# A change to a kernel

A Trainium2 kernel in raw Bass. Each change is traced through the code before it is run; then its result is given, and at the end why.

## The inputs

From the reference program:

~~~python
D_MODEL = 1024
BATCH = 1
SEQ = 256
DEPTH = 2
CHUNK = 64
N_EVEN = (DEPTH + 1) // 2
N_ODD = DEPTH // 2
EPS = 1e-6
ROPE_THETA = 10000.0
GM_GROUPS = 4
GM_GROUP_DIM = 128
GM_WIDTH = GM_GROUPS * GM_GROUP_DIM
GM_BLOCK = 128
MLA_HEADS = 8
MLA_Q_RANK = 384
MLA_KV_RANK = 256
MLA_NOPE = 64
MLA_ROPE = 32
MLA_V = 64
MLA_QK = MLA_NOPE + MLA_ROPE
ATTN_BLOCK = 128
EVEN_IN = 2 * GM_WIDTH + MLA_Q_RANK + MLA_KV_RANK + MLA_ROPE
EVEN_MIX = GM_WIDTH + MLA_HEADS * MLA_V
RET_HEADS = 4
RET_QK = 256
RET_V = 512
ODD_IN = 2 * RET_HEADS * RET_QK + 2 * RET_HEADS * RET_V
ODD_MIX = RET_HEADS * RET_V
D_FF = -(-8 * D_MODEL // (3 * 256)) * 256
D_FF_2 = 4096
LN_EPS = 1e-5
NORM_EPS = 1e-6
H_A = 4
DK_A = 128
DV_A = 128
CONV_K = 4
A_QK = H_A * DK_A
A_V = H_A * DV_A
H_B = 4
D_B = 128
B_PREV = 8
REL_CLIP = 128
B_W = H_B * D_B
H_C = 8
HKV_C = 2
G_C = H_C // HKV_C
D_C = 64
WINDOW = 128
C_PREV = WINDOW // CHUNK
C_Q = H_C * D_C
C_KV = HKV_C * D_C
N_BRANCH = 3
D_IN = sum(IN_SPLITS)
def setup_inputs(seed=0):
    out = dict(first_inputs(seed))
    for name, value in second_inputs(seed + 1).items():
        if name != "x":
            out[name + "_2"] = value
    return out
def setup_inputs(seed=0):
    import zlib
    import numpy as np
    out = dict(_drawn_inputs(seed))
    spreads = {}
    factors = {'mla_q_a_norm': 4.038,
     'mla_kv_a_norm': 2.821,
     'mla_k_norm': 3.88,
     'b_in_2': 8.0,
     'a_log_2': 4.578,
     'gdn_norm_g_2': 43.766,
     'rel_bias_2': 29.594,
     'sinks_2': 186.88,
     'b_gate_2': 8.0,
     'dt_bias_2': 2.832,
     'w_br_c_2': 2.714}
    for name, (base, spread) in spreads.items():
        noise = np.random.default_rng([zlib.crc32(name.encode()), seed]).standard_normal(out[name].shape)
        drawn = base * np.exp(spread * noise) if base else spread * noise
        out[name] = jnp.asarray(drawn.astype(out[name].dtype))
    for name, factor in factors.items():
        out[name] = (out[name] * factor).astype(out[name].dtype)
    return out
~~~

## The kernel

This version passes the check below. Parts that the changes do not touch are left out, as marked.

~~~python
from contextlib import ExitStack
import concourse.bass as bass
from concourse import mybir
import numpy as np
F32 = mybir.dt.float32
F32R = mybir.dt.float32r
U8 = mybir.dt.uint8
ALU = mybir.AluOpType
ACT = mybir.ActivationFunctionType
AX = mybir.AxisListType.X
NRAW, NHL, CW = 6, 5, 1024
ALPHA = float(4.0 ** 0.25)
# ... lines 13 to 33 left out
BLK = 16
# ... lines 35 to 45 left out
    for half in range(2):
# ... lines 47 to 74 left out
def chunk_of(ins, name, i):
    if name[:2] in ("fd", "sd"):
        per = 3 if name[0] == "f" else 4
        c = i % per * CW
        return ins[name][i // per, :, c:c + width(name, i)]
    if name in ("mw_v0", "mw_v1"):
# ... lines 81 to 86 stand in the diff
    def __init__(self, h, plan):
        self.h, self.n, self.plan, self.at = h, 0, plan, {}
    def up(self, *key, by=1):
        self.n += by
        assert key not in self.at, key
        self.at[key] = self.n
        return by
    def of(self, *key):
        return 1 if self.plan is None else self.plan[key]
# ... lines 96 to 98 left out
    def wait_ge(self, sig, *key):
        v = sig.of(*key)
        if self.seen.get(sig, 0) < v:
            self.seen[sig] = v
            self.e.wait_ge(sig.h, v)
# ... lines 104 to 156 left out
def lay_memory(nc, ctx, plan):
# ... lines 158 to 160 left out
    m.raw = sb("raw", [128, NRAW, CW])
# ... lines 162 to 165 left out
    m.xh, m.xl = m.xx[:, :, 0, :], m.xx[:, :, 1, :]
# ... lines 167 to 172 left out
    m.R = sb("R", [128, 2, 256])
    m.pk = sb("pk", [128, NPACK])
    m.cst = sb("cst", [128, 768])
    m.lvm = sb("lvm", [128, 5, 128], U8)
    m.rowc = sb("rowc", [128, 704])
    m.epsc = sb("epsc", [128, 5])
    junk = sb("junk", [128, 2])
    m.junk, m.junk0 = junk[:, 0:1], junk[:, 1:2]
# ... lines 181 to 194 left out
    m.ps = [ctx.enter_context(nc.psum_tensor(f"ps{i}", [128, 512], F32)) for i in range(8)]
    m.ident, m.ones = m.cst[:, 0:128], m.cst[:, 128:256]
    m.Ucum, m.nSU, m.NEGU = m.cst[:, 256:384], m.cst[:, 384:512], m.cst[:, 512:640]
    m.own16 = m.cst[:, 640:768]
    m.sqs = [m.t1[:, 0:2, :], m.t1[:, 2:4, :], m.t2[:, 0:2, :], m.t2[:, 2:4, :]]
    m.t8 = [m.t1[:, i, :] for i in range(4)] + [m.t2[:, i, :] for i in range(4)]
    c = Carve(arena, nar)
    m.xtm = c.get(2, 1024)
    m.sqt = arena[:, 0:2048]
    m.eRT = c.get(2)
    m.lat = c.get(5, 256)
# ... lines 206 to 224 left out
    m.negd, m.st, m.sm, m.nr, m.zf = c.get(384), c.get(5, 8), c.get(28, 8), c.get(2, 8), c.get(4, 256)
# ... lines 226 to 235 left out
    m.pr = [v[:, i, :] for v in (m.pre, wide[0], wide[1]) for i in range(4)]
    m.mo_bank = [2, 3, 4, 5, 0, 1, 6, 7]
    m.bq8 = m.rowc[:, ROWC:ROWC + 4]
    m.mgs = m.sqs
# ... lines 240 to 246 stand in the diff
    return m
SIGNALS = [
    "set",
    "whi",
    "wlo",
    "gemm",
    "trx",
    "stat",
    "xadd",
    "xsq",
# ... lines 257 to 312 left out
def tensor_program(e, m):
    w = Waits(e)
    s = m.sig
    ps = m.ps
# ... lines 317 to 319 left out
    xh, xl, h1, h2 = m.xh, m.xl, m.h1, m.h2
    def take(b, *readers):
        for sig, *key in free[b]:
            w.wait_ge(s[sig], *key)
        free[b] = list(readers)
        return ps[b]
# ... lines 326 to 345 left out
    def gemm_fm(name, i, out, ah, al, st=None):
        wh, wl = weights(name, i)
        for k in range(8):
            if st is not None:
                w.wait_ge(s["xlo"], st, k)
            c = k * 128
            t = mm3(out, wh[:, c:c + 128], wl[:, c:c + 128], ah[:, k, :], al[:, k, :], k == 0, k == 7)
        t.then_inc(s["gemm"].h, s["gemm"].up(name, i))
# ... lines 354 to 359 left out
    def gemm_first(st, specs, wide=False, a=m.xx):
        wv = []
        for k in range(8):
            w.wait_ge(s["xlo"], st, k)
            for n, (name, i, out) in enumerate(specs):
                if k == 0:
                    wv.append(weights(name, i))
                wh, wl = wv[n]
                c = k * 128
                if wide:
                    t = mm2(out, wh[:, c:c + 128], wl[:, c:c + 128], a[:, k], k == 0)
                else:
                    t = mm3(out, wh[:, c:c + 128], wl[:, c:c + 128], a[:, k, 0, :], a[:, k, 1, :], k == 0, k == 7)
                if k == 7:
                    t.then_inc(s["gemm"].h, s["gemm"].up(name, i))
    def gemm_tm(name, i0, outs, ah, al, K, kper, n, after=None, st=None):
# ... lines 376 to 391 left out
    def gemm_acc(name, i, ah, al, k, first, readers, half=None):
# ... lines 393 to 412 left out
    def rms_stats(st, RT=False, last=1, bank=7):
# ... lines 414 to 431 left out
    def layer_norm(st):
# ... lines 433 to 438 left out
        w.wait_ge(s["xadd"], st, 7)
        mm(b[:, 0:256], m.onm, m.x[:, 7, :], start=False, stop=True).then_inc(s["stat"].h, s["stat"].up(st, "mean"))
        w.wait_ge(s["xsq"], st, 7)
# ... lines 442 to 463 left out
            tile(n, 7).then_inc(s["gemm"].h, s["gemm"].up(*keys[n]))
# ... lines 465 to 469 left out
    def ffn(st, wg, wu, wd, nt, kind, then, ln, at=0):
# ... lines 471 to 510 left out
    def attend(tag, nh, qf, kf, vf, S, PT, bks, put, ready, go, vready=()):
        for h0 in range(0, nh, 4):
# ... lines 513 to 522 left out
            for i in range(4):
# ... lines 524 to 527 left out
                for j in range(3):
                    t = e.transpose(b[:, j * 128:j * 128 + 128], S[:, i, j * 128:j * 128 + 128], m.ident)
# ... lines 530 to 533 left out
            for i in range(4):
# ... lines 535 to 537 left out
                pt, v = PT[:, i, :], vf(h)
                mm(o, v[0], pt[:, 0:256], start=True, stop=False)
                mm(o[:, 128:256], v[1], pt[:, 256:384], start=False, stop=True).then_inc(
                    s["aps"].h, s["aps"].up("pv", tag, h))
# ... lines 542 to 550 stand in the diff
        wh, wl = weights("ew_pe", 0)
        b = take(5, ("edve", "kpf"))
        for k in range(8):
            c = slice(k * 32, k * 32 + 32)
            mm(b[0:32, :], wh[:, c], m.xx[:, k].rearrange("p a b -> p (a b)"), start=k == 0, stop=False)
            t = mm(b[0:32, 0:256], wl[:, c], xh[:, k, :], start=False, stop=True)
        t.then_inc(s["gemm"].h, s["gemm"].up("ew_pe", 0))
        bv = [take(6 + tt, ("eact", "v", tt)) for tt in range(2)]
        def value(c):
            wh, wl = weights("ew_v", c)
            for kk in range(2):
                k, cols = 2 * c + kk, slice(kk * 512, kk * 512 + 512)
                for tt in range(2):
                    sl = slice(tt * 128, tt * 128 + 128)
                    mm(bv[tt][:, :], xh[:, k, sl], wh[:, cols], start=k == 0, stop=False)
                    mm(bv[tt][:, :], xl[:, k, sl], wh[:, cols], start=False, stop=False)
                    t = mm(bv[tt][:, :], xh[:, k, sl], wl[:, cols], start=False, stop=k == 7)
            t.then_inc(s["gemm"].h, s["gemm"].up("ew_v", c))
        value(0)
        w.wait_ge(s["edve"], "kpf")
        b = take(5, ("edve", "kpe"))
        for tt in range(2):
            t = e.transpose(b[:, tt * 32:tt * 32 + 32], m.twk[0:32, 0, tt * 128:tt * 128 + 128], m.ident[0:32, 0:32])
        t.then_inc(s["eps"].h, s["eps"].up("kpe"))
# ... lines 575 to 580 stand in the diff
                t = mm(b[:, col:col + 1], m.sq[:, k, tt * 128:tt * 128 + 128], m.ones[:, 0:1])
        t.then_inc(s["esum"].h, s["esum"].up("rr"))
        w.wait_ge(s["gmw"], "in")
        b = take(3, ("eact", "gwT"))
        for g in range(4):
            t = e.transpose(b[:, g * 128:g * 128 + 128], m.gw[:, g, :], m.ident)
# ... lines 587 to 703 left out
    def hybrid(l):
# ... lines 705 to 900 left out
        side.finish()
        st = f"t{l}"
        gemm_first(f"g{l}", [(f"mw_o{l}", n, take(m.mo_bank[n], ("xadd", st, n))[:, 0:256]) for n in range(3)], a=m.mx)
        for n in range(3, 8):
            gemm_fm(f"mw_o{l}", n, take(m.mo_bank[n], ("xadd", st, n))[:, 0:256], m.mx[:, :, 0, :], m.mx[:, :, 1, :])
# ... lines 906 to 920 stand in the diff
    ffn("f1", "fg1", "fu1", "fd1", 22, "rms", "s00", False)
    for l in range(2):
        ffn(f"s0{l}", f"sg0{l}", f"su0{l}", f"sd0{l}", 32, "ln" if l else "plain", f"m{l}", True)
        hybrid(l)
        ffn(f"t{l}", f"sg1{l}", f"su1{l}", f"sd1{l}", 32, "ln", "s01" if l == 0 else "end", True, at=1)
    layer_norm("end")
    for hf in range(2):
        w.wait_ge(s["fin"], 4 * hf + 3)
        for tt in range(2):
            b = take(4 + tt * 2 + hf)
            for k in range(4):
                t = e.transpose(b[:, k * 128:k * 128 + 128], m.x[:, hf * 4 + k, tt * 128:tt * 128 + 128], m.ident)
            t.then_inc(s["trx"].h, s["trx"].up("out", hf, tt))
def scalar_program(e, m):
    w = Waits(e)
    s = m.sig
    ps = m.ps
    side = Sides()
    done = [0, 0]
    x, xh, h1, h2, R = m.x, m.xh, m.h1, m.h2, m.R
    def pk(name, i=0, n=1):
        return m.pk[:, OFF[name] + i:OFF[name] + i + n]
    def four(b):
        return ps[b][:, :].rearrange("p (a b) -> p a b", b=128)
    def two(b):
        return ps[b][:, :].rearrange("p (a b) -> p a b", b=256)
    def upper(c):
        cw = width(*ORDER[c])
        w.wait_ge(s[f"raw{c % NRAW}"], c)
        if c >= NHL:
            w.wait_ge(s["gemm"], *ORDER[c - NHL])
        e.activation(m.whi[:, c % NHL, 0:cw], m.raw[:, c % NRAW, 0:cw], ACT.Copy).then_inc(s["whi"].h, s["whi"].up(c))
    def chunk(n=1):
        while done[1] < min(done[0] + NHL, len(ORDER)):
            upper(done[1])
            done[1] += 1
        done[0] += n
    def prefetch(fn):
        e.activation(m.junk, m.epsc[:, 0:1], fn)
    def produce(n, ahead=0):
        for _ in range(n):
            if done[1] < min(done[0] + NHL + ahead, len(ORDER)):
                upper(done[1])
                done[1] += 1
# ... lines 965 to 977 stand in the diff
    def rms_tile(st, gname, n):
        w.wait_ge(s["xadd"], st, n)
        upper_x(st, gname, n)
        if gname is not None:
            e.activation(m.t8[n], x[:, n, :], ACT.Square).then_inc(s["xsq"].h, s["xsq"].up(st, n))
    def rms_stats(st, RT=False, nxt=None, bank=7):
        w.wait_ge(s["stat"], st)
        w.wait_ge(s["acc"], st)
        e.activation(m.t8[2], ps[bank][:, 0:256], ACT.Sqrt, bias=m.epsc[:, 0:1]).then_inc(
            s["root"].h, s["root"].up(st))
        if RT:
            w.wait_ge(s["stat"], st, "T")
            e.activation(m.epsc[:, 2:4], ps[6][:, 0:2], ACT.Sqrt, bias=m.epsc[:, 0:1]).then_inc(
# ... lines 991 to 993 left out
    def norm_tile(st, names, n, nz, bank):
        def square(k):
            w.wait_ge(s["ycen"] if k < nz else s["xadd"], st, k)
            e.activation(m.t8[k], x[:, k, :], ACT.Square).then_inc(s["xsq"].h, s["xsq"].up(st, k))
            if st != "end":
                e.activation(m.RX[:, k, 0, 0:256], x[:, k, :], ACT.Copy, scale=pk(names[0], k)).then_inc(
                    s["rxh"].h, s["rxh"].up(st, k))
        if n == nz - 1:
            prefetch(ACT.Sqrt)
            if st != "end":
                e.activation(m.RX[:, :, 0, 256], pk(names[0], 0, 8), ACT.Copy).then_inc(
                    s["rgh"].h, s["rgh"].up(st, 0))
                e.activation(m.RX[:, :, 0, 257], pk(names[1], 0, 8), ACT.Copy).then_inc(s["rgh"].h, s["rgh"].up(st))
            w.wait_ge(s["stat"], st, "c")
            e.activation(m.t8[7], ps[bank][:, 0:256], ACT.Copy, scale=4.0).then_inc(s["ctr"].h, s["ctr"].up(st))
# ... lines 1009 to 1012 left out
    def layer_norm(st, names):
# ... lines 1014 to 1017 left out
        e.activation(R[:, 0, :], ps[6][:, 0:256], ACT.Copy).then_inc(s["mean"].h, s["mean"].up(st))
        e.activation(m.t8[1], ps[6][:, 0:256], ACT.Square).then_inc(s["msq"].h, s["msq"].up(st))
        w.wait_ge(s["var"], st)
        e.activation(m.t8[3], m.t8[2], ACT.Sqrt, bias=m.epsc[:, 1:2]).then_inc(s["root"].h, s["root"].up(st))
        for k in range(8):
# ... lines 1023 to 1027 left out
            e.activation(xh[:, k, :], v, ACT.Identity, bias=pk(names[1], k)).then_inc(s["xhi"].h, s["xhi"].up(st, k))
# ... lines 1029 to 1031 left out
    def full(st, bname, k):
        v = x[:, k, :]
        w.wait_ge(s["xlo"], st, k)
        e.activation(v, v, ACT.Identity, bias=pk(bname, k)).then_inc(s["xfull"].h, s["xfull"].up(st, k))
    def ffn(st, wg, wu, wd, nt, kind, tile, bname=None):
        def raw(j):
            return kind == "ln" and j < 3
        def hidden(j):
            w.wait_ge(s["fmul"], st, j)
            e.activation(m.H[:, j, 0, :], m.t2[:, j % 4, :], ACT.Copy, scale=-0.5 if raw(j) else 1.0).then_inc(
# ... lines 1042 to 1055 left out
        for j in range(nt):
# ... lines 1057 to 1061 left out
            if raw(j):
# ... lines 1063 to 1065 left out
                e.activation(g, g, ACT.Silu, scale=-1.0, bias=m.wgb[:, 2 * j, 1:2]).then_inc(
# ... lines 1067 to 1090 left out
    def attend(tag, nh, S, PT, st, bks, sink, put, go):
        for h0 in range(0, nh, 4):
# ... lines 1093 to 1104 left out
            for i in range(4):
                if i % 2 == 0:
                    yield from go(h0, f"t{i // 2}")
                w.wait_ge(s["aps"], "t", tag, h0 + i)
                e.activation(PT[:, i, :], ps[bks[i % 2]][:, 0:384], ACT.Copy).then_inc(
                    s["aact"].h, s["aact"].up("pt", tag, h0 + i))
            for i in range(4):
                if i % 2 == 0:
# ... lines 1113 to 1120 stand in the diff
        for _ in range(2):
            chunk()
        for i in range(5):
            dst = m.cq[:, i, :] if i < 3 else m.ckv[:, i - 3, :]
            w.wait_ge(s["edve"], "lat", i)
            e.activation(m.sq[:, i, :], dst, ACT.Square).then_inc(s["eact"].h, s["eact"].up("sq", i))
        chunk()
        for i in range(5):
            dst = m.cq[:, i, :] if i < 3 else m.ckv[:, i - 3, :]
            g = pk("qan", i) if i < 3 else pk("kvan", i - 3)
            hh = h1[0][:, i, :] if i < 3 else h2[0][:, i - 3, :]
            e.activation(hh, dst, ACT.Copy, scale=g).then_inc(s["hhi"].h, s["hhi"].up("e", i))
# ... lines 1133 to 1135 left out
        e.activation(m.rr[:, 0:2], ps[4][:, 0:2], ACT.Sqrt, bias=m.epsc[:, 0:1], scale=1.0 / 384).then_inc(
            s["root"].h, s["root"].up("rr", 0))
        e.activation(m.rr[:, 2:4], ps[4][:, 2:4], ACT.Sqrt, bias=m.epsc[:, 0:1], scale=1.0 / 256).then_inc(
            s["root"].h, s["root"].up("rr", 1))
        w.wait_ge(s["eps"], "gw")
        e.activation(m.gwT, four(3), ACT.Copy).then_inc(s["eact"].h, s["eact"].up("gwT"))
        def ukv(half):
            chunk()
            for tt in range(2):
                w.wait_ge(s["gemm"], "ew_ukv", half)
                w.wait_ge(s["rstd"], "rr")
                e.activation(m.kvT[:, tt, half * 512:half * 512 + 512], ps[tt][:, :], ACT.Copy,
                             scale=m.rr[:, 6 + tt:7 + tt]).then_inc(s["eact"].h, s["eact"].up("kv", half, tt))
        def uq(half):
            for _ in range(3):
                chunk()
            for tt in range(2):
                i0 = half * 16 + tt * 8
                w.wait_ge(s["gemm"], "ew_uq", 3 * half + 2)
                e.activation(m.qkT[:, i0:i0 + 4, :].rearrange("p a b -> p (a b)"), ps[2 + tt][:, 0:384], ACT.Copy,
                             scale=m.rr[:, 4 + tt:5 + tt]).then_inc(s["eact"].h, s["eact"].up("q", half, tt))
        ot = set()
        def put(h):
            j = h // 2
            if h % 2 == 1:
                w.wait_ge(s["aps"], "pv", ("e", h // 4), h % 4)
                e.activation(h2[0][:, j, :], ps[6 + j % 2][:, 0:256], ACT.Copy).then_inc(
                    s["hhi"].h, s["hhi"].up("eo", j))
                ot.add(j)
        def heads(half):
# ... lines 1166 to 1172 left out
            e.activation(sv, v, ACT.Square).then_inc(s["eact"].h, s["eact"].up("hsq", half))
            yield from side.at(EVEN_ACT[half]["r"])
            w.wait_ge(s["edve"], "sum", half)
            e.activation(m.sqt[:, 1536 + half * 16:1552 + half * 16], m.rr[:, 8 + half * 16:24 + half * 16], ACT.Sqrt,
                         bias=m.epsc[:, 0:1], scale=1.0 / 96).then_inc(s["root"].h, s["root"].up("h", half))
            yield from side.at(EVEN_ACT[half]["f"])
            for q, name, dst in ((0, "q", m.eqF), (1, "k", m.ekF)):
                for g in range(2):
                    h0 = half * 4 + 2 * g
                    w.wait_ge(s["eps"], "f", half, name, g)
                    e.activation(dst[0:96, h0:h0 + 2, :], two(EVEN_F[half][q] + g)[0:96], ACT.Copy).then_inc(
# ... lines 1184 to 1197 left out
        for c in (2, 3):
            chunk()
            if c == 3:
                for tt in range(2):
                    w.wait_ge(s["gemm"], "ew_v", 3)
                    w.wait_ge(s["rstd"], "e", "T")
                    e.activation(m.evT[:, tt, :], ps[6 + tt][:, :], ACT.Gelu_apprx_tanh, scale=m.eRT[:, tt:tt + 1]).then_inc(
# ... lines 1205 to 1207 left out
                e.activation(s8, v8, ACT.Square).then_inc(s["eact"].h, s["eact"].up("vsq"))
            side.step()
        for i in range(4):
            chunk()
            if i == 1:
                w.wait_ge(s["edve"], "vsum")
                e.activation(m.rr[:, 48:56], m.rr[:, 40:48], ACT.Sqrt, bias=m.epsc[:, 0:1], scale=1.0 / 128).then_inc(
# ... lines 1215 to 1219 left out
        for g in range(4):
            w.wait_ge(s["edve"], "a", g)
            w.wait_ge(s["eps"], "sg", g)
            e.activation(h1[0][:, g, :], m.lat[:, g, :], ACT.Copy).then_inc(s["hhi"].h, s["hhi"].up("ea", g))
# ... lines 1224 to 1231 left out
    def odd():
        for cg in range(4):
# ... lines 1234 to 1237 left out
            for tt in range(2):
                w.wait_ge(s["gemm"], "ow_v", cg * 4 + 3)
                w.wait_ge(s["rstd"], "o", "T")
                e.activation(m.ovT[:, tt, cg * 512:cg * 512 + 512], ps[2 * (cg % 2) + tt][:, :], ACT.Copy,
                             scale=m.oRT[:, tt:tt + 1]).then_inc(s["ract"].h, s["ract"].up("v", cg, tt))
# ... lines 1243 to 1288 left out
    def hybrid(l):
# ... lines 1290 to 1302 left out
        def raw(i):
# ... lines 1304 to 1363 left out
        def delta():
# ... lines 1365 to 1402 left out
            for lv in range(4, 7):
                yield from side.at(14 + 3 * lv)
                for n in range(2):
                    w.wait_ge(s["dps"], l, "Y", lv, n)
                    e.activation(m.Y[:, 4 * n:4 * n + 4, :], four(pe4[n]), ACT.Copy).then_inc(
                        s["dact"].h, s["dact"].up(l, "Y", lv, n))
            yield from side.at(35)
            for n in range(2):
                w.wait_ge(s["dps"], l, "U", n)
                e.activation(m.U[:, 4 * n:4 * n + 4, :], four(pe4[n]), ACT.Copy).then_inc(
                    s["dact"].h, s["dact"].up(l, "U", n))
            w.wait_ge(s["dps"], l, "wT")
            e.activation(m.wT, four(pe4[2]), ACT.Copy).then_inc(s["dact"].h, s["dact"].up(l, "wT"))
            yield from side.at(36)
            w.wait_ge(s["dps"], l, "S1")
            e.activation(m.S1, four(pe4[3]), ACT.Copy).then_inc(s["dact"].h, s["dact"].up(l, "S1"))
            o_ = m.cv[:, 8:12, :]
            w.wait_ge(s["dps"], l, "o", 0)
            e.activation(o_[:, :, 0:128], four(pe4[0]), ACT.Copy).then_inc(s["dact"].h, s["dact"].up(l, "o", 0))
            yield from side.at(40)
            w.wait_ge(s["dps"], l, "o", 1)
            e.activation(o_[:, :, 128:256], four(pe4[2]), ACT.Copy).then_inc(s["dact"].h, s["dact"].up(l, "o", 1))
            sqo = [m.Y.rearrange("p (a b) c -> p a (b c)", b=2)[:, 2 * p:2 * p + 2, :] for p in range(2)]
            w.wait_ge(s["dact"], l, "o", 1)
            for p in range(2):
                e.activation(sqo[p], o_[:, 2 * p:2 * p + 2, :], ACT.Square).then_inc(
# ... lines 1429 to 1431 left out
            e.activation(m.nr[:, 0, :], ps[4][:, 0:8], ACT.Sqrt, bias=m.epsc[:, 4:5], scale=1.0 / 128).then_inc(
                s["dact"].h, s["dact"].up(l, "root"))
            for p in range(2):
                yield from side.at(46 + p)
                for k in (2 * p, 2 * p + 1):
                    w.wait_ge(s["ddve"], l, "on", p)
                    w.wait_ge(s["gemm"], f"mw_br{l}", 11)
                    e.activation(h2[0][:, k, :], o_[:, k, :], ACT.Copy).then_inc(s["hhi"].h, s["hhi"].up("a", l, k))
# ... lines 1440 to 1458 left out
        for i in range(8):
            chunk()
            dst, nm = (m.qb[:, i, :], "bqb") if i < 4 else (m.kb[:, i - 4, :], "bkb")
            w.wait_ge(s["gemm"], f"mw_qkb{l}", i)
            e.activation(dst, ps[i % 2][:, 0:256], ACT.Identity, bias=pk(f"{nm}{l}", i % 4)).then_inc(
# ... lines 1464 to 1478 left out
        def split(p):
            w.wait_ge(s["merge"], l, 0, p, 1)
            for k in (2 * p, 2 * p + 1):
                e.activation(m.mx[:, k, 0, :], m.mgs[p][:, k % 2, :], ACT.Copy).then_inc(
# ... lines 1483 to 1506 left out
        for n in range(2, 8):
            if n < 7:
                chunk()
            if n == 2:
# ... lines 1511 to 1519 stand in the diff
    prefetch(ACT.Sqrt)
    odd()
    rms_parts("f1", "nf1", ("f1",))
    ffn("f1", "fg1", "fu1", "fd1", 22, "rms", lambda n: rms_tile("s00", None, n))
# ... lines 1524 to 1530 left out
        st, names = "s01" if l == 0 else "end", (f"l3g{l}", f"l3b{l}")
        ffn(f"t{l}", f"sg1{l}", f"su1{l}", f"sd1{l}", 32, "ln", lambda n: norm_tile(st, names, n, 3, 4), f"l2b{l}")
        layer_norm(st, names)
    for hf in range(2):
        w.wait_ge(s["trx"], "out", hf, 1)
        e.activation(m.otm[:, 1, hf * 512:hf * 512 + 512], ps[6 + hf][:, :], ACT.Copy).then_inc(
            s["ocpa"].h, s["ocpa"].up(hf))
def vector_program(e, m):
    w = Waits(e)
    s = m.sig
    ps = m.ps
    side = Sides()
    done, behind = [0, 0], [0]
    x, xh, xl, h1, h2, R = m.x, m.xh, m.xl, m.h1, m.h2, m.R
    def pk(name, i=0, n=1):
        return m.pk[:, OFF[name] + i:OFF[name] + i + n]
# ... lines 1547 to 1550 left out
    def two(b):
        return ps[b][:, :].rearrange("p (a b) -> p a b", b=256)
    def both(dst, b):
        return e.tensor_reduce(dst, b[:, :].rearrange("p (a b) -> p b a", a=2), AX, ALU.add)
    def lower(c):
        cw = width(*ORDER[c])
        w.wait_ge(s["whi"], c)
        e.tensor_tensor(m.wlo[:, c % NHL, 0:cw], m.raw[:, c % NRAW, 0:cw], m.whi[:, c % NHL, 0:cw].bitcast(F32),
                        ALU.subtract).then_inc(s["wlo"].h, s["wlo"].up(c))
    def chunk(n=1):
        while done[1] < min(done[0] + NHL - behind[0], len(ORDER)):
# ... lines 1562 to 1570 stand in the diff
        e.scalar_tensor_tensor(v, v, alpha, two(p), ALU.mult, ALU.add).then_inc(s["xadd"].h, s["xadd"].up(st, p))
    def low(dst, src, hi, sig, *key):
        w.wait_ge(s[sig[0]], *key)
        e.tensor_tensor(dst, src, hi.bitcast(F32), ALU.subtract).then_inc(s[sig[1]].h, s[sig[1]].up(*key))
    def produce(n, ahead=0):
        for _ in range(n):
            if done[1] < min(done[0] + NHL + ahead, len(ORDER)):
                lower(done[1])
                done[1] += 1
# ... lines 1580 to 1583 left out
    def add_wide(st, n, alpha, gemm, bank):
# ... lines 1585 to 1587 left out
        e.scalar_tensor_tensor(v, v, alpha, b[:, 0:256], ALU.mult, ALU.add).then_inc(
            s["xadd"].h, s["xadd"].up(st, n, "part"))
        w.wait_ge(s["xadd"], st, n, "part")
        e.tensor_tensor(v, v, b[:, 256:512], ALU.add).then_inc(s["xadd"].h, s["xadd"].up(st, n))
    def add_one(st, n, alpha, gemm, bank):
# ... lines 1593 to 1595 left out
        e.scalar_tensor_tensor(v, v, alpha, ps[bank][:, 0:256], ALU.mult, ALU.add).then_inc(
            s["xadd"].h, s["xadd"].up(st, n))
    def lower_x(st, gname, k):
        if gname is None:
            low(xl[:, k, :], x[:, k, :], xh[:, k, :], ("xhi", "xlo"), st, k)
        else:
# ... lines 1602 to 1617 stand in the diff
        w.wait_ge(s["xsq"], st, 2)
        w.wait_ge(s["acc"], st, 0)
        e.tensor_tensor(acc, acc, m.sqs[2], ALU.add).then_inc(s["acc"].h, s["acc"].up(st, 1))
        w.wait_ge(s["xsq"], st, 3)
        w.wait_ge(s["acc"], st, 1)
        e.tensor_tensor(acc, acc, m.sqs[3], ALU.add).then_inc(s["acc"].h, s["acc"].up(st))
    def rms_tile(st, gname, n, gemm):
        add_wide(st, n, 1.0, gemm, 4 + n % 4)
        lower_x(st, gname, n)
        if gname is None or n in (0, 7):
            return
        w.wait_ge(s["xsq"], st, n)
# ... lines 1630 to 1633 left out
    def rms_stats(st, RT=None):
        w.wait_ge(s["root"], st)
        e.reciprocal(R[:, 0, :], m.t8[2]).then_inc(s["rstd"].h, s["rstd"].up(st))
        if RT is not None:
            w.wait_ge(s["root"], st, "T")
            e.reciprocal(RT, m.epsc[:, 2:4]).then_inc(s["rstd"].h, s["rstd"].up(st, "T"))
    def norm_tile(st, names, n, nz, add, gemm, bank, late=False):
# ... lines 1641 to 1648 left out
        if n == 1:
            w.wait_ge(s["xadd"], st, 1)
            e.tensor_tensor(m.t8[6], x[:, 0, :], x[:, 1, :], ALU.add).then_inc(s["acc"].h, s["acc"].up(st, "c"))
        if n == nz - 1:
# ... lines 1653 to 1659 left out
            w.wait_ge(s["xadd"], st, n)
            for k in range(nz):
                v = x[:, k, :]
                e.tensor_tensor(v, v, m.t8[7], ALU.subtract).then_inc(s["ycen"].h, s["ycen"].up(st, k))
            for k in range(nz, 8):
                v = x[:, k, :]
                e.scalar_tensor_tensor(v, v, ALPHA, m.t8[7], ALU.mult, ALU.subtract).then_inc(
# ... lines 1667 to 1682 left out
    def total(st, k, nz):
        w.wait_ge(s["ycen"] if k < nz else s["xadd"], st, k)
        if k > 1:
            w.wait_ge(s["ysum"], st, k - 1)
        e.tensor_tensor(R[:, 0, :], x[:, 0, :] if k == 1 else R[:, 0, :], x[:, k, :], ALU.add).then_inc(
            s["ysum"].h, s["ysum"].up(st, k))
    def squares(st, k):
        w.wait_ge(s["xsq"], st, k)
# ... lines 1691 to 1693 left out
    def raw_low(st, names, k):
        w.wait_ge(s["rxh"], st, k)
        e.scalar_tensor_tensor(m.RX[:, k, 1, 0:256], x[:, k, :], pk(names[0], k), m.RX[:, k, 0, 0:256].bitcast(F32),
                               ALU.mult, ALU.subtract).then_inc(s["rxl"].h, s["rxl"].up(st, k))
    def layer_norm(st, names):
        def centre(p):
            v = x[:, 2 * p:2 * p + 2, :]
            w.wait_ge(s["xsq"], st, 2 * p + 1)
            e.tensor_tensor(v, v, R[:, 0:1, :].broadcast_to([128, 2, 256]), ALU.subtract).then_inc(
# ... lines 1703 to 1705 left out
        e.tensor_tensor(m.t8[2], ps[7][:, 0:256], m.t8[1], ALU.subtract).then_inc(s["var"].h, s["var"].up(st))
# ... lines 1707 to 1709 left out
        e.reciprocal(R[:, 1, :], m.t8[3]).then_inc(s["rstd"].h, s["rstd"].up(st))
# ... lines 1711 to 1714 left out
        for k in range(9):
            if k < 8:
                w.wait_ge(s["rstd"], st)
                w.wait_ge(s["cen"], st, k // 2)
                e.scalar_tensor_tensor(x[:, k, :], x[:, k, :], pk(names[0], k), R[:, 1, :], ALU.mult, ALU.mult).then_inc(
# ... lines 1720 to 1732 left out
    def raw(dst, b, i, key, bias=None):
# ... lines 1734 to 1745 left out
    def ffn(st, wg, wu, wd, nt, kind, half, tile):
# ... lines 1747 to 1770 left out
        def hidden_low(j):
            if kind == "ln" and j < 3:
                w.wait_ge(s["hhi"], st, j)
                e.scalar_tensor_tensor(m.H[:, j, 1, :], m.t2[:, j % 4, :], -half, m.H[:, j, 0, :].bitcast(F32), ALU.mult,
                                       ALU.subtract).then_inc(s["hlo"].h, s["hlo"].up(st, j))
# ... lines 1776 to 1790 left out
        for j in range(nt):
# ... lines 1792 to 1802 left out
            if rms:
                w.wait_ge(s["rstd"], st)
                w.wait_ge(s["fsum"], st, j, 0)
                e.tensor_tensor(g, g, R[:, 0, :], ALU.mult).then_inc(s["fpre"].h, s["fpre"].up(st, j, 0))
# ... lines 1807 to 1821 left out
    def attend(tag, nh, bias, S, st, bks, put, scale, go, sink=None, slope=None):
# ... lines 1823 to 1871 left out
    def even():
        w.wait_ge(s["pk"], "in")
        rms_parts("e", "nm0", None)
        chunk(2)
        chunk()
        rms_stats("e", m.eRT)
        for i in range(5):
            if i >= 3:
                chunk()
# ... lines 1881 to 1887 stand in the diff
            if n == 1:
                w.wait_ge(s["edve"], "sqs", 0)
            e.tensor_tensor(m.sq[:, k, :], m.sq[:, k, :], m.sq[:, i, :], ALU.add).then_inc(
                s["edve"].h, s["edve"].up("sqs", n))
        w.wait_ge(s["gemm"], "ew_pe", 0)
        e.tensor_reduce(m.twk[0:32, 0, :], ps[5][0:32, :].rearrange("p (a b) -> p b a", a=2), AX, ALU.add).then_inc(
            s["edve"].h, s["edve"].up("kpf"))
        for i in range(5):
            dst = m.cq[:, i, :] if i < 3 else m.ckv[:, i - 3, :]
# ... lines 1897 to 1900 left out
            e.scalar_tensor_tensor(hl, dst, g, hh.bitcast(F32), ALU.mult, ALU.subtract).then_inc(
# ... lines 1902 to 1924 left out
        def heads(half):
            v = m.qkT[:, half * 16:half * 16 + 16, :]
            yield from side.at(EVEN_DVE[half]["k"])
            for tt in range(2):
                i0 = half * 16 + tt * 8 + 4
                kk = m.kvT[:, tt, half * 512:half * 512 + 512].rearrange("p (h d) -> p h d", d=128)
# ... lines 1931 to 1939 left out
            e.tensor_reduce(rs, sv, AX, ALU.add).then_inc(s["edve"].h, s["edve"].up("sum", half))
# ... lines 1941 to 1955 left out
            x1 = v[:, :, 64:80].rearrange("p (t h) d -> p t h d", t=2)
            x2 = v[:, :, 80:96].rearrange("p (t h) d -> p t h d", t=2)
# ... lines 1958 to 1963 left out
            e.tensor_tensor(tm_[0], x1, C, ALU.mult).then_inc(s["edve"].h, s["edve"].up("r0", half))
            e.tensor_tensor(tm_[1], x2, Sn, ALU.mult).then_inc(s["edve"].h, s["edve"].up("r1", half))
            e.tensor_tensor(tm_[2], x2, C, ALU.mult).then_inc(s["edve"].h, s["edve"].up("r2", half))
            e.tensor_tensor(tm_[3], x1, Sn, ALU.mult).then_inc(s["edve"].h, s["edve"].up("r3", half))
            w.wait_ge(s["edve"], "r3", half)
            e.tensor_tensor(x1, tm_[0], tm_[1], ALU.subtract).then_inc(s["edve"].h, s["edve"].up("rot1", half))
            e.tensor_tensor(x2, tm_[2], tm_[3], ALU.add).then_inc(s["edve"].h, s["edve"].up("rot", half))
# ... lines 1971 to 1996 left out
                e.tensor_reduce(m.rr[:, 40:48], s8, AX, ALU.add).then_inc(s["edve"].h, s["edve"].up("vsum"))
# ... lines 1998 to 2017 left out
            e.tensor_tensor(tw, tw, m.euF[:, g, :], ALU.mult).then_inc(s["edve"].h, s["edve"].up("a", g))
# ... lines 2019 to 2030 left out
    def odd():
# ... lines 2032 to 2040 left out
        for i in range(8):
# ... lines 2042 to 2058 left out
            dst = (m.oqF if q == 0 else m.okF)[:, 2 * h:2 * h + 2, :]
# ... lines 2060 to 2116 left out
    def hybrid(l):
# ... lines 2118 to 2192 left out
        def delta():
# ... lines 2194 to 2261 left out
            for j in range(BLK - 1):
# ... lines 2263 to 2265 left out
                R = ps[pe4[j // 4]][:, j % 4 * 128:j % 4 * 128 + 128].rearrange("p (a i) -> p a i", i=BLK)
# ... lines 2267 to 2301 left out
            e.tensor_tensor(m.U[:, 4:8, :], m.U[:, 4:8, :], four(pe4[1]), ALU.subtract).then_inc(
# ... lines 2303 to 2319 left out
            for p in range(2):
# ... lines 2321 to 2324 left out
                e.tensor_tensor(v, v, two(pe4[p + 1]), ALU.mult).then_inc(s["ddve"].h, s["ddve"].up(l, "on", p))
# ... lines 2326 to 2343 left out
        for i in range(4):
# ... lines 2345 to 2347 left out
            if i == 3 and l == 0:
                w.wait_ge(s["lvm"], "in")
                e.tensor_copy(m.lvm[:, :, :], m.lvf).then_inc(s["set"].h, s["set"].up("lvm"))
# ... lines 2351 to 2366 left out
        for p in range(4):
# ... lines 2368 to 2372 left out
            e.tensor_tensor(v, v, two(p % 2), ALU.mult).then_inc(s["merge"].h, s["merge"].up(l, 2, p, 0))
        def branch(br, till):
            for p in range(4):
# ... lines 2376 to 2386 left out
                e.tensor_tensor(g, g, two(1), ALU.mult).then_inc(s["merge"].h, s["merge"].up(l, br, p, 0))
                w.wait_ge(s["merge"], l, br, p, 0)
                e.tensor_tensor(v, v, g, ALU.add).then_inc(s["merge"].h, s["merge"].up(l, br, p, 1))
        def split(p):
            for k in (2 * p, 2 * p + 1):
                low(m.mx[:, k, 1, :], m.mgs[p][:, k % 2, :], m.mx[:, k, 0, :], ("xhi", "xlo"), f"g{l}", k)
# ... lines 2393 to 2399 left out
                chunk()
            norm_tile(f"t{l}", (f"l2g{l}", f"l2b{l}"), n, 3, add_one, (f"mw_o{l}", n), m.mo_bank[n], late=True)
            if 3 <= n < 7:
                chunk()
    e.memset(m.epsc[:, 0:1], 1e-6).then_inc(s["set"].h, s["set"].up("e6"))
# ... lines 2405 to 2414 stand in the diff
    odd()
    rms_parts("f1", "nf1", ("ow_out", 12))
    ffn("f1", "fg1", "fu1", "fd1", 22, "rms", 1.0, lambda n, gemm: rms_tile("s00", None, n, gemm))
    for l in range(2):
        st, names = f"m{l}", (f"l1g{l}", f"l1b{l}")
# ... lines 2420 to 2424 left out
        st, names = "s01" if l == 0 else "end", (f"l3g{l}", f"l3b{l}")
# ... lines 2426 to 2428 left out
    for hf in range(2):
        w.wait_ge(s["trx"], "out", hf, 0)
        e.tensor_copy(m.otm[:, 0, hf * 512:hf * 512 + 512], ps[4 + hf][:, :]).then_inc(s["ocpd"].h, s["ocpd"].up(hf))
def gpsimd_program(e, m, ins):
    w = Waits(e)
    s = m.sig
    def pk(name, i=0, n=1):
        return m.pk[:, OFF[name] + i:OFF[name] + i + n]
    def norm(st, nt):
        for j in range(nt):
# ... lines 2439 to 2441 left out
            e.tensor_tensor(g, g, m.R[:, 0, :], ALU.mult).then_inc(s["fnrm"].h, s["fnrm"].up(st, j))
    def hybrid(l):
# ... lines 2444 to 2456 left out
        e.dma_start(m.E, ins["blk"]).then_inc(s["blk"].h, s["blk"].up(l, by=16))
# ... lines 2458 to 2478 left out
    w.wait_ge(s["cst"], "in")
# ... lines 2480 to 2483 left out
def sync_program(e, m, ins, out):
    w = Waits(e)
    s = m.sig
    c_ = ins["consts"]
    def load(sig, key, dst, src):
        e.dma_start(dst, src).then_inc(s[sig].h, s[sig].up(key, by=16))
    def col(n):
        return c_[:, COFF[n]:COFF[n] + dict(CONSTS)[n]]
    def constants(c):
        if c == 4:
# ... lines 2494 to 2496 left out
            load("mk", "in", m.mk, col("mask"))
        if c == AT["ow_v", 0] + 10:
            w.wait_ge(s["gemm"], "ow_v", 0)
            load("cc", "in", m.cc, col("cc").rearrange("p (a b) -> p a b", b=256))
            load("ss", "in", m.ss, col("ss").rearrange("p (a b) -> p a b", b=256))
            load("dtr", "in", m.dtr, col("dtr").rearrange("p (a b) -> p a b", b=256))
        for l in range(2):
            if c == AT[f"mw_a{l}", 0] + 10:
                w.wait_ge(s["gemm"], f"mw_a{l}", 5)
                load("rowc", l, m.rowc[:, 0:ROWC], ins[f"rowc{l}"].partition_broadcast(128))
                load("negd", l, m.negd, col("negd"))
            if c == AT[f"mw_a{l}", 0] + 17:
# ... lines 2509 to 2518 stand in the diff
        r = c % NRAW
        e.dma_start(m.raw[:, r, 0:width(name, i)], chunk_of(ins, name, i)).then_inc(s[f"raw{r}"].h, s[f"raw{r}"].up(c, by=16))
    for hf in range(2):
        for tt, done in enumerate(("ocpd", "ocpa")):
            w.wait_ge(s[done], hf)
            load("out", (hf, tt), out[tt * 128:tt * 128 + 128, hf * 512:hf * 512 + 512],
                 m.otm[:, tt, hf * 512:hf * 512 + 512])
    w.wait_ge(s["out"], (1, 1))
def emit(nc, ins, out, plan):
# ... lines 2528 to 2579 left out
    pk = [cols(a["norm_mix"][0]), cols(a["norm_mix"][1]), cols(a["norm_ffn"][0]), cols(a["norm_ffn"][1]),
          cols(a["gm_v_norm"][0]), cols(a["mla_q_a_norm"][0]), cols(a["mla_kv_a_norm"][0]), cols(a["ret_out_norm"][0])]
# ... lines 2582 to 2654 left out
def kernel(**inputs):
# ... lines 2656 to 2662 left out
    def build(plan):
        nc = _bacc.Bacc("TRN2", target_bir_lowering=False, num_devices=1)
        ins = {k[3:]: nc.dram_tensor(k, v.shape, _mybir.dt.from_np(v.dtype), kind="ExternalInput").ap()
# ... lines 2666 to 2671 left out
~~~

## The check

Each version is built for the chip and then run in the instruction-level simulator with its race detector on. The run must end, and the outputs must be finite and agree with the reference within bounds. A version can fail by a data race, a semaphore race, a deadlock, NaN or inf, wrong values, a read of memory that it has not written, or a refusal by the build. The simulator fills memory that was never written with NaN and refuses most reads of bytes that still belong to an earlier tile.

## Change 1, to the kernel above

~~~diff
--- before.py
+++ after.py
@@ -81,6 +81,8 @@
         return ins[name][i, :, 0:width(name, i)]
     return ins[name][i]
 AT = {key: c for c, key in enumerate(ORDER)}
+def in_bank(k):
+    return k % 7 + 1, k // 7
 def first_bank(kind, j):
     return 2 * ((j + (2 if kind == "rms" else 0)) % 4)
 class Sig:
@@ -240,7 +242,7 @@
     m.otm = arena[:, 0:2048].rearrange("p (a b) -> p a b", b=1024)
     def sig(name):
         return Sig(ctx.enter_context(nc.semaphore(f"s_{name}")), plan and plan[name])
-    names = ["x", "cst", "pk", "lvm", "out"] + [f"raw{i}" for i in range(NRAW)]
+    names = ["x0", "x1", "x2", "x3", "id", "cst", "pk", "lvm", "out"] + [f"raw{i}" for i in range(NRAW)]
     names += ["rowa", "gmw", "cs", "mk", "cc", "ss", "dtr", "rowc", "relb", "negd", "blk"]
     names += SIGNALS
     m.sig = {n: sig(n) for n in names}
@@ -542,9 +544,10 @@
                 if i == 1:
                     yield from go(h0, "p1")
     def even():
-        gemm_first("e", [("ew_c", 0, take(0, ("edve", "lat", 0))[:, 0:256])])
-        for i in range(1, 3):
-            gemm_fm("ew_c", i, take(i, ("edve", "lat", i))[:, 0:256], xh, xl)
+        b = take(0, ("edve", "lat", 0), ("edve", "lat", 1))
+        gemm_first("e", [("ew_c", 0, b[:, 0:256])])
+        gemm_fm("ew_c", 1, b[:, 256:512], xh, xl)
+        gemm_fm("ew_c", 2, take(2, ("edve", "lat", 2))[:, 0:256], xh, xl)
         rms_stats("e", RT=True)
         for i in range(3, 5):
             gemm_fm("ew_c", i, take(i, ("edve", "lat", i))[:, 0:256], xh, xl)
@@ -575,6 +578,7 @@
         value(1)
         b = take(4, ("root", "rr", 1))
         w.wait_ge(s["edve"], "sqs", 2)
+        w.wait_ge(s["cst"], "in")
         for kind, k in ((0, 0), (1, 3)):
             for tt in range(2):
                 col = kind * 2 + tt
@@ -906,15 +910,15 @@
             if n == 3:
                 centre(st, 1)
     w.wait_ge(s["set"], "onm")
-    w.wait_ge(s["cst"], "in")
-    w.wait_ge(s["x"], "in")
-    for p in range(4):
-        b = take(p, ("xadd", "in", p))
-        for kk in range(2):
-            for tt in range(2):
-                t = e.transpose(b[:, kk * 256 + tt * 128:kk * 256 + tt * 128 + 128],
-                                m.xtm[:, tt, (2 * p + kk) * 128:(2 * p + kk + 1) * 128], m.ident)
-        t.then_inc(s["trx"].h, s["trx"].up("in", p))
+    w.wait_ge(s["id"], "in")
+    for k in range(8):
+        n, half = in_bank(k)
+        w.wait_ge(s[f"x{k // 2}"], "in")
+        b = take(n, ("xhi", "e", k), ("xlo", "e", k), *([("xadd", "in", n - 1)] if half or n > 1 else []))
+        for tt in range(2):
+            t = e.transpose(b[:, half * 256 + tt * 128:half * 256 + tt * 128 + 128],
+                            m.xtm[:, tt, k * 128:k * 128 + 128], m.ident)
+        t.then_inc(s["trx"].h, s["trx"].up("in", k))
     even()
     ffn("f0", "fg0", "fu0", "fd0", 22, "rms", "o", False)
     odd()
@@ -965,13 +969,26 @@
     def upper_x(st, gname, k):
         g = {} if gname is None else {"scale": pk(gname, k)}
         e.activation(xh[:, k, :], x[:, k, :], ACT.Copy, **g).then_inc(s["xhi"].h, s["xhi"].up(st, k))
+    def rms_first():
+        prefetch(ACT.Sqrt)
+        w.wait_ge(s["pk"], "in")
+        for k in range(8):
+            n, half = in_bank(k)
+            w.wait_ge(s["trx"], "in", k)
+            e.activation(xh[:, k, :], two(n)[:, half, :], ACT.Copy, scale=pk("nm0", k)).then_inc(
+                s["xhi"].h, s["xhi"].up("e", k))
+            if k == 1:
+                produce(1)
+        produce(2)
+        for p, (a, b) in enumerate(((0, 7), (1, 2), (3, 4), (5, 6))):
+            w.wait_ge(s["xadd"], "in", a)
+            w.wait_ge(s["xadd"], "in", b % 7)
+            e.activation(m.sqs[p], x[:, a:b + 1:b - a, :], ACT.Square).then_inc(s["xsq"].h, s["xsq"].up("e", p))
     def rms_parts(st, gname, xin):
         for p in range(4):
             w.wait_ge(s["xadd"], *xin, p)
             for k in (2 * p, 2 * p + 1):
                 upper_x(st, gname, k)
-        if st == "e":
-            produce(3)
         prefetch(ACT.Sqrt)
         for p in range(4):
             e.activation(m.sqs[p], x[:, 2 * p:2 * p + 2, :], ACT.Square).then_inc(s["xsq"].h, s["xsq"].up(st, p))
@@ -1113,8 +1130,7 @@
                     yield from go(h0, f"p{i // 2}")
                 put(h0 + i)
     def even():
-        w.wait_ge(s["pk"], "in")
-        rms_parts("e", "nm0", ("in",))
+        rms_first()
         chunk(2)
         chunk()
         rms_stats("e", RT=True)
@@ -1511,9 +1527,6 @@
                 w.wait_ge(s["xlo"], f"g{l}", 7)
             norm_tile(f"t{l}", (f"l2g{l}", f"l2b{l}"), n, 3, 1)
     w.wait_ge(s["set"], "onm")
-    e.activation(m.junk0, m.epsc[:, 0:1], ACT.Copy)
-    upper(done[1])
-    done[1] += 1
     even()
     rms_parts("f0", "nf0", ("f0",))
     ffn("f0", "fg0", "fu0", "fd0", 22, "rms", lambda n: rms_tile("o", "nm1", n))
@@ -1562,9 +1575,10 @@
             lower(done[1])
             done[1] += 1
         done[0] += n
-    def take_in(p):
-        w.wait_ge(s["trx"], "in", p)
-        e.tensor_copy(x[:, 2 * p:2 * p + 2, :], two(p)).then_inc(s["xadd"].h, s["xadd"].up("in", p))
+    def take_in(k):
+        w.wait_ge(s["xhi"], "e", 7 if k == 0 else k)
+        dst, src = (x[:, 0:8:7, :], two(1)) if k == 0 else (x[:, k, :], ps[k + 1][:, 0:256])
+        e.tensor_copy(dst, src).then_inc(s["xadd"].h, s["xadd"].up("in", k))
     def add_pair(st, p, alpha, gemm):
         v = x[:, 2 * p:2 * p + 2, :]
         w.wait_ge(s["gemm"], gemm[0], gemm[1] + p)
@@ -1602,16 +1616,25 @@
             w.wait_ge(s["xhi"], st, k)
             e.scalar_tensor_tensor(xl[:, k, :], x[:, k, :], pk(gname, k), xh[:, k, :].bitcast(F32),
                                    ALU.mult, ALU.subtract).then_inc(s["xlo"].h, s["xlo"].up(st, k))
+    def rms_first():
+        for k in range(8):
+            n, half = in_bank(k)
+            w.wait_ge(s["xhi"], "e", k)
+            e.scalar_tensor_tensor(xl[:, k, :], two(n)[:, half, :], pk("nm0", k), xh[:, k, :].bitcast(F32),
+                                   ALU.mult, ALU.subtract).then_inc(s["xlo"].h, s["xlo"].up("e", k))
+            if k == 1:
+                produce(1)
+        produce(2)
+        for k in range(7):
+            take_in(k)
     def rms_parts(st, gname, gemm):
-        for p in range(4):
-            if gemm is not None:
+        if st == "e":
+            rms_first()
+        else:
+            for p in range(4):
                 add_pair(st, p, 1.0, gemm)
-            for k in (2 * p, 2 * p + 1):
-                lower_x(st, gname, k)
-            if st == "e" and p < 2:
-                take_in(p + 2)
-        if st == "e":
-            produce(3)
+                for k in (2 * p, 2 * p + 1):
+                    lower_x(st, gname, k)
         acc = m.sqs[0]
         w.wait_ge(s["xsq"], st, 1)
         e.tensor_tensor(acc, m.sqs[0], m.sqs[1], ALU.add).then_inc(s["acc"].h, s["acc"].up(st, 0))
@@ -1881,7 +1904,7 @@
             dst = m.cq[:, i, :] if i < 3 else m.ckv[:, i - 3, :]
             w.wait_ge(s["gemm"], "ew_c", i)
             w.wait_ge(s["rstd"], "e")
-            e.tensor_tensor(dst, ps[i][:, 0:256], R[:, 0, :], ALU.mult).then_inc(s["edve"].h, s["edve"].up("lat", i))
+            e.tensor_tensor(dst, ps[0][:, 256:512] if i == 1 else ps[i][:, 0:256], R[:, 0, :], ALU.mult).then_inc(s["edve"].h, s["edve"].up("lat", i))
         chunk()
         for n, (k, i) in enumerate(((0, 1), (0, 2), (3, 4))):
             w.wait_ge(s["eact"], "sq", i)
@@ -2405,10 +2428,6 @@
     e.memset(m.epsc[:, 1:2], 1e-5).then_inc(s["set"].h, s["set"].up("e5"))
     e.memset(m.epsc[:, 4:5], 128 * 1e-6 * 1e-6).then_inc(s["set"].h, s["set"].up("e12"))
     e.memset(m.onm, 1.0 / 1024).then_inc(s["set"].h, s["set"].up("onm"))
-    for p in range(2):
-        take_in(p)
-    lower(done[1])
-    done[1] += 1
     even()
     rms_parts("f0", "nf0", ("ew_out", 4))
     ffn("f0", "fg0", "fu0", "fd0", 22, "rms", 1.0, lambda n, gemm: rms_tile("o", "nm1", n, gemm))
@@ -2509,10 +2528,19 @@
                 load("relb", l, m.bb, ins[f"relb{l}"])
                 if l == 0:
                     load("lvm", "in", m.lvf, ins["lvmask"])
-    load("x", "in", m.xtm, ins["x"].rearrange("(a p) d -> p a d", p=128))
-    load("cst", "in", m.cst[:, :], c_[:, 0:768])
-    load("pk", "in", m.pk[:, :], ins["pack"])
+    xin = ins["x"].rearrange("(a p) d -> p a d", p=128)
+    def first(c):
+        if c == 0:
+            load("id", "in", m.ident, c_[:, 0:128])
+            load("x0", "in", m.xtm[:, :, 0:256], xin[:, :, 0:256])
+            load("pk", "in", m.pk[:, :], ins["pack"])
+        elif c == 1:
+            for p in range(1, 4):
+                load(f"x{p}", "in", m.xtm[:, :, p * 256:p * 256 + 256], xin[:, :, p * 256:p * 256 + 256])
+        elif c == 3:
+            load("cst", "in", m.cst[:, 128:768], c_[:, 128:768])
     for c, (name, i) in enumerate(ORDER):
+        first(c)
         constants(c)
         if c >= NRAW:
             w.wait_ge(s["wlo"], c - NRAW)
~~~

### Trace

**Step 1. Hunks in order.**
- `in_bank(k)` is new: k=0 gives (1,0), k=1..6 give (k+1,0), k=7 gives (1,1).
- Semaphores: `x` becomes `x0..x3` plus `id`, four more.
- Tensor `even`: `ew_c` 0 and 1 share bank 0 (columns 0:256 and 256:512); `ew_c` 2 stays in bank 2.
- Tensor: a `cst` wait is added before the `m.ones` sums.
- Tensor input transposes: eight groups into banks 1..7, `trx` keys in 0..7.
- Scalar: `rms_first` is added. It reads PSUM for `xh`, then squares strided pairs of x. The branch for "e" leaves `rms_parts`.
- Scalar `even` calls `rms_first`; the early junk0 copy and `upper` are removed.
- Vector: `take_in(k)` has seven keys; `rms_first` makes `xl` from PSUM; `rms_parts` branches.
- Vector: `lat` 1 reads `ps[0][:, 256:512]`; the early `take_in` and `lower` are removed.
- Sync: the loads are split and interleaved with the raw chunks.

**Step 2. Transposes and bank 1.** k=0 calls `take(1, ("xhi","e",0), ("xlo","e",0))`; no `xadd` reader is listed, since half is 0 and n is 1. k=1 takes bank 2 with `xadd` key n-1 = 1. k=6 takes bank 7 with key 6. k=7 takes bank 1 again: it waits for `xhi` e 0 and `xlo` e 0, then lists `xhi` 7, `xlo` 7 and `xadd` in 0. Can the k=7 write meet a reader of bank 1? The two earlier readers are awaited. The third is `take_in(0)`, and it runs after `w.wait_ge(s["xhi"], "e", 7)`, which follows `trx` in 7. No overlap. The transpose may clear written bits of the bank, but half 0 keeps its data, as the Trainium skill's PSUM page says of `first_mm`, and nothing accumulates there.

**Step 3. Does the k=7 wait form a cycle?** Tensor needs `xlo` e 0 from Vector, which needs `xhi` e 0 from Scalar, which needs `trx` in 0 and `pk`. Scalar after k=1 runs `produce(1)`: `upper(0)` waits for raw0 chunk 0, issued by sync in trip c=0 with no wait. Vector after k=1 runs `lower(0)`, which waits for `whi` 0. Neither needs `trx` in 7. Tensor also needs `x3`, issued at c=1 without a wait. No cycle.

**Step 4. Scalar against Vector on one bank.** Scalar reads bank n for `xhi` e k. Vector's `scalar_tensor_tensor` on that bank follows `w.wait_ge(s["xhi"], "e", k)`, and `take_in(k)` is later still on Vector. Two engines never read one bank together. The instruction has one PSUM tensor input, `two(n)[:, half, :]`, with `xh` in SBUF and `pk` as pointer scalar, so the one-PSUM-input rule holds. The values equal x times g minus xh, as before.

**Step 5. Is x complete?** `take_in(0)` copies `two(1)`, [128,2,256], to `x[:, 0:8:7, :]`, rows 0 and 7. Bank 1 half 0 holds k=0 and half 1 holds k=7: a match. `take_in(k)` for 1..6 copies `ps[k + 1][:, 0:256]`, the bank of k. Rows 0..7 are all covered. Scalar squares (0,7) as 0:8:7 and waits for in 0 and 7%7=0; (1,2) as 1:3:1 waits for 1 and 2; (5,6) waits for 5 and 6. Slices stay inside 8 rows. `xsq` keys e 0..3 match the `acc` waits: 1 (hence 0), 2, 3. The sum covers the same eight squares.

**Step 6. Chunk counters.** Scalar: `produce(1)`+`produce(2)` gives done[1]=3, done[0]=0. `chunk(2)` adds 3 and 4, done[0]=2. `chunk()` runs to 7: `upper(5)` waits for `gemm` ORDER[0], `upper(6)` for ORDER[1] and for raw slot 0 refilled after `wlo` 0. Vector: 0, then 1 and 2, then takes and `acc`, then 3 and 4. Vector's `acc` needs Scalar's squares, which need `xadd`; Scalar has issued uppers 1 and 2 already, needing only raw data. Tensor's `ew_c` 0..2 need early chunks and `xlo` e, all issued before any wait on `stat`. The order is acyclic.

**Step 7. Shared bank 0.** Does `ew_c` 1's `k == 0` start harm `ew_c` 0? It clears the bits of the bank only; `ew_c` 0 is finished and receives no more adds. The groups run one after the other, on disjoint columns. Could Vector read columns 0:256 for `lat` 0 while tensor writes 256:512, a bank collision? The read waits for `gemm` ew_c 0, which alone would leave it open. It also runs after `w.wait_ge(s["rstd"], "e")`: `rstd` follows `root`, which follows `stat` e, and tensor issues `rms_stats` after `ew_c` 2. Matmuls complete in program order, so bank 0 is quiet. The next `take(0)` waits for both `lat` 0 and `lat` 1.

**Step 8. Other banks in `even`.** `take(2)` waits for `xhi`/`xlo` e 1 and `xadd` in 1; banks 3 to 6 likewise have listed readers. `rms_stats` writes banks 7 and 6, and its body is left out. Even without a take there, Vector issues all seven copies before `acc` e, and Scalar waits for that `acc` before its Sqrt. Whether the RT sums on bank 6 sit behind `acc` or behind a take cannot be read. A bank-tracked take is the visible style, so a small doubt remains.

**Step 9. Constants.** The columns from 128 arrive at c=3. Who reads `m.ones` early? The rr sums now wait for `cst`. The RT statistics feed a Sqrt with bias 1e-6 and no scale, so they need a mean, which is what `m.onm` = 1/1024 gives, not `ones`. Gpsimd keeps `w.wait_ge(s["cst"], "in")`. Later tensor uses follow the new wait. `m.ident` is covered by the `id` wait before the first transpose.

**Step 10. Removed waits.** Scalar's `pk` wait sits inside `rms_first` before the first `pk("nm0", k)`. Vector's `pk` wait still opens `even`. `prefetch` reads `epsc[:, 0:1]` after the `set` onm wait. The old `x` semaphore is waited on only in the replaced tensor line, as far as printed. Hidden waits on `trx` or `xadd` key ("in", 3) would now mean less than "all in"; none is visible. For xtm's bytes, later Scalar work follows `trx` in 7, and Vector's follows `xhi` e 7.

**Step 11. Loads.** `xtm[:, :, 256p:256p+256]` matches `xin` slice shapes [128,2,256]. x0 serves k=0,1 and x3 serves k=6,7, as `k // 2` says. Each load has its own semaphore, so no partial counts mix. Four more semaphores are a small addition to the printed list, far from the 256 on the core, of which some are reserved.

**Step 12. Weighing.** Riskiest is Vector's read of bank 0 for `lat` 0 beside the `ew_c` 1 write; `w.wait_ge(s["rstd"], "e")` closes it. Next is bank 1's reuse, closed by `take` and the `xhi` 7 wait. What is left is an unseen wait on an old "in" key, or the left-out `rms_stats` body. The forecast is a pass.

Verdict before the run: it passes the check (chance of passing: 85 in 100).

### Result

The version passed the check. It also gave the right result on a Trainium2 chip.

## Why change 1 passed

A near version failed with a semaphore race:

~~~text
SemaphoreRace: PE (I-11641) waits for semaphore $100 s_x >= 16, which can be met by SP (I-56) (incremented it to 16) and also by SP (I-61) (incremented it to 64): on hardware the wait may pass after either.
~~~

From that version to this one (the hunks that bear on the fault; 8 others are left out):

~~~diff
--- before.py
+++ after.py
@@ -241,5 +243,5 @@
     def sig(name):
         return Sig(ctx.enter_context(nc.semaphore(f"s_{name}")), plan and plan[name])
-    names = ["x", "id", "cst", "pk", "lvm", "out"] + [f"raw{i}" for i in range(NRAW)]
+    names = ["x0", "x1", "x2", "x3", "id", "cst", "pk", "lvm", "out"] + [f"raw{i}" for i in range(NRAW)]
     names += ["rowa", "gmw", "cs", "mk", "cc", "ss", "dtr", "rowc", "relb", "negd", "blk"]
     names += SIGNALS
@@ -909,12 +912,12 @@
     w.wait_ge(s["set"], "onm")
     w.wait_ge(s["id"], "in")
-    for p in range(4):
-        w.wait_ge(s["x"], p)
-        b = take(4 + p, ("xadd", "in", p), ("xsq", "e", p), ("xhi", "e", 2 * p + 1), ("xlo", "e", 2 * p + 1))
-        for kk in range(2):
-            for tt in range(2):
-                t = e.transpose(b[:, kk * 256 + tt * 128:kk * 256 + tt * 128 + 128],
-                                m.xtm[:, tt, (2 * p + kk) * 128:(2 * p + kk + 1) * 128], m.ident)
-        t.then_inc(s["trx"].h, s["trx"].up("in", p))
+    for k in range(8):
+        n, half = in_bank(k)
+        w.wait_ge(s[f"x{k // 2}"], "in")
+        b = take(n, ("xhi", "e", k), ("xlo", "e", k), *([("xadd", "in", n - 1)] if half or n > 1 else []))
+        for tt in range(2):
+            t = e.transpose(b[:, half * 256 + tt * 128:half * 256 + tt * 128 + 128],
+                            m.xtm[:, tt, k * 128:k * 128 + 128], m.ident)
+        t.then_inc(s["trx"].h, s["trx"].up("in", k))
     even()
     ffn("f0", "fg0", "fu0", "fd0", 22, "rms", "o", False)
@@ -2530,9 +2533,9 @@
         if c == 0:
             load("id", "in", m.ident, c_[:, 0:128])
-            load("x", 0, m.xtm[:, :, 0:256], xin[:, :, 0:256])
+            load("x0", "in", m.xtm[:, :, 0:256], xin[:, :, 0:256])
             load("pk", "in", m.pk[:, :], ins["pack"])
         elif c == 1:
             for p in range(1, 4):
-                load("x", p, m.xtm[:, :, p * 256:p * 256 + 256], xin[:, :, p * 256:p * 256 + 256])
+                load(f"x{p}", "in", m.xtm[:, :, p * 256:p * 256 + 256], xin[:, :, p * 256:p * 256 + 256])
         elif c == 3:
             load("cst", "in", m.cst[:, 128:768], c_[:, 128:768])
~~~

The easiest place to break is the split input load. Three more `xtm` loads are issued at `c == 1` with no printed wait on the first, so several can be in flight together. The passing version calls `load(f"x{p}", "in", ...)` and `w.wait_ge(s[f"x{k // 2}"], "in")`, so each count has one producer.

The near version used `load("x", p, ...)` and `w.wait_ge(s["x"], p)`. Its key 0 means 16, and the message says that wait can be met by SP (I-56), which brought `s_x` to 16, and by SP (I-61), which brought it to 64. Those are likely the first and fourth x loads.

The message states the deciding rule. The Trainium skill's DMA page gives the ground: up to 16 engines finish independently, so in-flight DMAs that share a semaphore can fill each other's count. It asks for one semaphore per in-flight slot.

The other risks are closed by lines too. The second use of bank 1 is held by `take` on `xhi` and `xlo` e 0. `take_in(0)` waits for `xhi` e 7. Vector reads bank 0 only after `w.wait_ge(s["rstd"], "e")`, when the second group there has finished.

The trace in hindsight. Step 11 names the decisive point: each x load has its own semaphore, "so no partial counts mix", with `k // 2` picking the right one. It did not rank this as the riskiest place; the last step chose bank 0, which step 7 had closed through `rstd`. Step 8 rested on the left-out body of Tensor's `rms_stats`, step 9's mean on the same body, step 10 on unseen waits with old "in" keys, and step 11's total on the left-out signal list. The pass settles those doubts for the simulator; the chip run shows only that the result was right there.

To carry over. When one DMA load is split into several that are in flight together, check that no wait can be met by increments of a load that it does not count, because a shared count can be reached by another load's increments.
